# A change to a kernel

A Trainium2 kernel in Tile. Each change is traced through the code before it is run; then its result is given, and at the end why.

## The inputs

From the reference program:

~~~python
D_MODEL = 1024
BATCH = 1
SEQ = 512
DEPTH = 1
HEAD_DIM = 64
SWA_HEADS = 8
SWA_KV_HEADS = 2
SWA_GROUP = SWA_HEADS // SWA_KV_HEADS
WINDOW = 128
DIFF_HEADS = 4
DIFF_VDIM = 2 * HEAD_DIM
BLOCK = 128
D_FF = 2816
CONV_WIDTH = 3
RMS_EPS = 1e-6
NEG_INF = -1e30
SWA_Q = SWA_HEADS * HEAD_DIM
SWA_KV = SWA_KV_HEADS * HEAD_DIM
DIFF_QK = DIFF_HEADS * 2 * HEAD_DIM
DIFF_V = DIFF_HEADS * DIFF_VDIM
IN_COLS = SWA_Q + 2 * SWA_KV + 2 * DIFF_QK + DIFF_V + 2 * D_MODEL
kernel_name = "hybrid_swa_sink_diffattn_alibi_convffn_adaln"
_drawn_inputs = setup_inputs
def setup_inputs(seed: int = 0) -> dict:
    key = jax.random.key(seed)
    ks = jax.random.split(key, 20)
    nrm = lambda k, shape, s: jax.random.normal(k, shape, jnp.float32) * s
    D = D_MODEL
    return {
        "x": nrm(ks[0], (BATCH, SEQ, D), 1.0),
        "c": nrm(ks[1], (BATCH, D), 1.0),
        "w_ada": nrm(ks[2], (DEPTH, D, 6 * D), 0.5 * D ** -0.5),
        "b_ada": nrm(ks[3], (DEPTH, 6 * D), 0.02),
        "norm1_g": 1.0 + nrm(ks[4], (DEPTH, D), 0.02),
        "w_in": nrm(ks[5], (DEPTH, D, IN_COLS), D ** -0.5),
        "swa_sinks": nrm(ks[6], (DEPTH, SWA_HEADS), 1.0),
        "diff_lambda": nrm(ks[7], (DEPTH, 4, HEAD_DIM), 0.1),
        "diff_subln_g": 1.0 + nrm(ks[8], (DEPTH, DIFF_VDIM), 0.02),
        "w_branch_swa": nrm(ks[9], (DEPTH, SWA_Q, D), SWA_Q ** -0.5),
        "w_branch_diff": nrm(ks[10], (DEPTH, DIFF_V, D), DIFF_V ** -0.5),
        "w_out": nrm(ks[11], (DEPTH, D, D), D ** -0.5),
        "norm2_g": 1.0 + nrm(ks[12], (DEPTH, D), 0.02),
        "w_up": nrm(ks[13], (DEPTH, D, 2 * D_FF), D ** -0.5),
        "conv_w": nrm(ks[14], (DEPTH, CONV_WIDTH, D_FF), CONV_WIDTH ** -0.5),
        "conv_b": nrm(ks[15], (DEPTH, D_FF), 0.02),
        "w_down": nrm(ks[16], (DEPTH, D_FF, D), D_FF ** -0.5),
        "final_g": 1.0 + nrm(ks[17], (D,), 0.02),
    }
def setup_inputs(seed=0):
    import zlib
    import numpy as np
    out = dict(_drawn_inputs(seed))
    spreads = {}
    factors = {'norm1_g': 8.0,
     'swa_sinks': 100.505,
     'diff_lambda': 3.973,
     'diff_subln_g': 27.309,
     'norm2_g': 8.0,
     'conv_b': 22.233,
     'final_g': 24.826}
    for name, (base, spread) in spreads.items():
        noise = np.random.default_rng([zlib.crc32(name.encode()), seed]).standard_normal(out[name].shape)
        drawn = base * np.exp(spread * noise) if base else spread * noise
        out[name] = __import__('jax').numpy.asarray(drawn.astype(out[name].dtype))
    for name, factor in factors.items():
        out[name] = (out[name] * factor).astype(out[name].dtype)
    return out
~~~

## The kernel

This version passes the check below. Parts that the changes do not touch are left out, as marked.

~~~python
from contextlib import ExitStack
import concourse.bass as bass
import concourse.tile as tile
from concourse import mybir
from concourse.masks import make_identity
from concourse._compat import with_exitstack
F32 = mybir.dt.float32
F32R = mybir.dt.float32r
AF = mybir.ActivationFunctionType
ALU = mybir.AluOpType
PSUM = bass.MemoryType.PSUM
P = 128
D = 1024
S = 512
KT = D // P
NT = S // P
DFF = 2816
FT = DFF // P
EPS = 1e-6
NEG = -1e30
LAM_INIT = 0.2
SWA_PAIRS = 4
# ... lines 23 to 28 stand in the diff
COL_QD = 768
COL_KD = 1280
COL_VD = 1792
COL_GA = 2304
COL_GD = 3328
@with_exitstack
def kernel_body(
    ctx: ExitStack,
    tc: tile.TileContext,
    x: bass.AP,
    c: bass.AP,
    w_ada: bass.AP,
    b_ada: bass.AP,
    norm1_g: bass.AP,
    w_in: bass.AP,
    swa_sinks: bass.AP,
    diff_lambda: bass.AP,
    diff_subln_g: bass.AP,
    w_branch_swa: bass.AP,
    w_branch_diff: bass.AP,
    w_out: bass.AP,
    norm2_g: bass.AP,
    w_up: bass.AP,
    conv_w: bass.AP,
    conv_b: bass.AP,
    w_down: bass.AP,
    final_g: bass.AP,
    out: bass.AP,
):
    nc = tc.nc
    xd, wada, win, wout, wup, wdown = x[0], w_ada[0], w_in[0], w_out[0], w_up[0], w_down[0]
    wba, wbd, od = w_branch_swa[0], w_branch_diff[0], out[0]
    def pool(name, bufs=1, space=None, stack=ctx):
        kw = {} if space is None else {"space": space}
        return stack.enter_context(tc.tile_pool(name=name, bufs=bufs, reuse_waits="tile", **kw))
    cpool = pool("const")
    big = pool("big")
    wp = pool("w")
    ps = pool("ps", space=PSUM)
    def bank(tag, bufs, shape, name, dt=F32):
        return ps.tile(shape, dt, tag=tag, bufs=bufs, name=name)
    def fbank(name):
        return bank("f", 2, [P, S], name)
    def sbank(name, shape=(P, S)):
        return bank("s", 3, list(shape), name)
    def tbank(name, shape=(P, S)):
        return bank("t", 2, list(shape), name)
    def vbank(name):
        return bank("v", 1, [P, S], name)
    def raw_tile(shape, name):
        return wp.tile(shape, F32, tag="raw", bufs=4, name=name)
    def split_pair(raw, shape, name):
        hi = wp.tile(shape, F32R, tag="whi", bufs=WB, name=name + "_h")
        lo = wp.tile(shape, F32R, tag="wlo", bufs=WB, name=name + "_l")
        split(hi, lo, raw)
        return hi, lo
    def split(hi, lo, src):
        nc.scalar.copy(hi, src)
        nc.vector.tensor_sub(lo, src, hi.bitcast(F32))
    def mm3(o, lh, ll, rh, rl, start, stop):
        nc.tensor.matmul(o, lh, rh, start=start, stop=False)
        nc.tensor.matmul(o, lh, rl, start=False, stop=False)
        nc.tensor.matmul(o, ll, rh, start=False, stop=stop)
    def mm3_rows(groups):
        for a, b, start, stop in ((0, 0, True, False), (0, 1, False, False), (1, 0, False, True)):
            for o, lhs, rhs in groups:
                nc.tensor.matmul(o, lhs[a], rhs[b], start=start, stop=stop)
    ident = cpool.tile([P, P], F32, name="ident")
    make_identity(nc, ident)
    ones = cpool.tile([P, P], F32, name="ones")
    nc.gpsimd.memset(ones, 1.0)
    warm = cpool.tile([P, 1], F32, name="warm")
    nc.vector.memset(warm, 0.0)
    nc.scalar.activation(warm, warm, AF.Exp)
    onesr = cpool.tile([P, P], F32R, name="onesr")
    nc.vector.tensor_copy(onesr, ones)
# ... lines 105 to 110 left out
    dsw = cpool.tile([P, 256], F32, name="dsw")
    nc.gpsimd.iota(dsw, [[1, 256]], base=-128, channel_multiplier=-1, allow_small_or_imprecise_dtypes=True)
    nc.gpsimd.affine_select(dsw, dsw, [[-1, 256]], ALU.is_ge, NEG, base=128, channel_multiplier=1)
    nc.gpsimd.affine_select(dsw, dsw, [[1, 256]], ALU.is_gt, NEG, base=0, channel_multiplier=-1)
    ddf = cpool.tile([P, 512], F32, name="ddf")
    nc.gpsimd.iota(ddf, [[1, 512]], base=-384, channel_multiplier=-1, allow_small_or_imprecise_dtypes=True)
    nc.gpsimd.affine_select(ddf, ddf, [[-1, 512]], ALU.is_ge, NEG, base=384, channel_multiplier=1)
# ... lines 118 to 121 left out
    nc.scalar.dma_start(rows[0:16, :], b_ada[0, 0 : 2 * D].rearrange("(a p) -> a p", p=P))
# ... lines 123 to 125 left out
    sink = cpool.tile([P, 8], F32, name="sink")
    lamv = cpool.tile([P, 4, 64], F32, name="lamv")
    pc8 = tbank("pc8", (P, 8))
    nc.tensor.transpose(pc8, crow8, ident[:8, :8])
    def rstd_start(ssq, n, d, wpool, plus=None):
        ms = wpool.tile([P, n], F32, tag="rs_a", bufs=3, name="ms")
        if plus is None:
            nc.vector.tensor_scalar(ms, ssq, 1.0 / d, EPS, ALU.mult, ALU.add)
        else:
            nc.vector.scalar_tensor_tensor(ms, ssq, 1.0 / d, plus, ALU.mult, ALU.add)
# ... lines 136 to 138 left out
    def rstd_end(dst, ms, r0, n, wpool):
        t = wpool.tile([P, n], F32, tag="rs_b", bufs=3, name="rt")
        if n == 1:
            nc.vector.scalar_tensor_tensor(t, r0, r0, ms, ALU.mult, ALU.mult)
# ... lines 143 to 145 left out
        nc.vector.scalar_tensor_tensor(dst, t, -3.0, r0, ALU.add, ALU.mult)
    def rstd_m2(dst, ssq, n, d, wpool, plus=None):
        rstd_end(dst, *rstd_start(ssq, n, d, wpool, plus), n, wpool)
    hTh = big.tile([P, KT, S], F32R, tag="hTh", name="hTh")
    hTl = big.tile([P, KT, S], F32R, tag="hTl", name="hTl")
    p1 = ExitStack()
    pp = pool("p1", stack=p1)
    xn = pp.tile([P, NT, D], F32, name="xn")
    groups = ((0,), (1,), (2, 3), (4, 5), (6, 7))
    adaw, w0 = {}, {}
    def load_ada(g):
        k, m = g[0], len(g)
        aw = pp.tile([P, 2, KT, m * P], F32, tag="adaw", bufs=2, name=f"adaw{k}")
        for j, base in ((0, D), (1, 0)):
# ... lines 160 to 164 left out
    for t in range(NT):
        nc.sync.dma_start(xn[:, t], xd[t * P : (t + 1) * P, :])
    for g in groups:
        if g[0]:
            load_ada(g)
        for k in g:
            r = raw_tile([P, 768], f"w0_{k}")
            nc.sync.dma_start(r, win[k * P : (k + 1) * P, 0:768])
            w0[k] = r
    nc.sync.dma_start(sink, swa_sinks[0].partition_broadcast(P))
# ... lines 175 to 179 left out
    acc6 = [fbank("a0"), fbank("a1"), sbank("a2"), sbank("a3"), sbank("a4"), vbank("a5")]
    man = ExitStack()
    man.enter_context(tc.manual_schedule(engines={nc.vector.engine, nc.scalar.engine, nc.tensor.engine}))
    cs = cpool.tile([P, 8], F32, name="cs")
    nc.scalar.activation(cs, pc8, AF.Exp, scale=-1.0)
    nc.vector.tensor_scalar_add(cs, cs, 1.0)
# ... lines 186 to 195 left out
    ac, mods, wts = {}, {}, {}
    def ac_ops(gi, lo, hi):
        g = groups[gi]
        if lo == 0:
            ac[gi] = [pp.tile([P, 2, len(g) * P], F32, tag=f"ac{b}", bufs=2, name=f"ac{gi}_{b}") for b in range(2)]
# ... lines 201 to 209 left out
    def modulate(gi):
        for i, k in enumerate(groups[gi]):
            pa = tbank(f"pa{k}", (P, 2))
            for j in range(2):
                nc.tensor.matmul(
                    pa[:, j : j + 1], ac[gi][0][:, j, i * P : (i + 1) * P], ones[:, 0:1], start=True, stop=True
                )
            m = pp.tile([P, 2], F32, tag="mod", bufs=3, name=f"mod{k}")
            nc.vector.scalar_tensor_tensor(
                m[:, 0:1], pa[:, 0:1], bsc1[:, k : k + 1], n1g[:, k : k + 1], ALU.add, ALU.mult
# ... lines 220 to 222 left out
    def w0_views(k):
        wh, wl = wts[k]
        return [
            a.rearrange(f, **n)
            for a, f, n in (
                (w0[k][:, 0:512], "p (a i d) -> p i a d", dict(a=2, i=4)),
                (wh[:, 0:512], "p (i a d) -> p i a d", dict(i=4, a=2)),
                (wl[:, 0:512], "p (i a d) -> p i a d", dict(i=4, a=2)),
            )
        ]
    def split_hi(k):
        pl, nb = (wp, WB) if k % 2 == 0 else (pp, 2)
        wh = pl.tile([P, 768], F32R, tag="whi", bufs=nb, name=f"w0h{k}")
        wl = pl.tile([P, 768], F32R, tag="wlo", bufs=nb, name=f"w0l{k}")
        wts[k] = (wh, wl)
        rq, wq, lq = w0_views(k)
        nc.scalar.copy(wq, rq)
        nc.scalar.copy(wh[:, 512:768], w0[k][:, 512:768])
    def split_lo(k):
        wh, wl = wts[k]
        rq, wq, lq = w0_views(k)
        nc.vector.tensor_tensor(lq, rq, wq.bitcast(F32), ALU.subtract)
        nc.vector.tensor_sub(wl[:, 512:768], w0[k][:, 512:768], wh[:, 512:768].bitcast(F32))
    hfs = {}
    def h_tile(k):
        pt = tbank(f"xt{k}")
        for t in range(NT):
            nc.tensor.transpose(pt[:, t * P : (t + 1) * P], xn[:, t, k * P : (k + 1) * P], ident)
        hf = pp.tile([P, S], F32, tag="hf", bufs=2, name=f"hf{k}")
        nc.scalar.activation(hf, pt, AF.Identity, bias=mods[k][:, 1:2], scale=mods[k][:, 0:1])
        nc.scalar.copy(hTh[:, k], hf)
        hfs[k] = hf
    def h_low(k):
        nc.vector.tensor_sub(hTl[:, k], hfs[k], hTh[:, k].bitcast(F32))
    def mm_k(k, tiles=range(6)):
        wh, wl = wts[k]
        for i in tiles:
            sl = slice(i * P, (i + 1) * P)
            mm3(acc6[i], wh[:, sl], wl[:, sl], hTh[:, k], hTl[:, k], k == 0, k == KT - 1)
    def keep_warm(n):
        for i in range(n):
            nc.tensor.matmul(acc6[5][:, :P], ident, ones, start=True, stop=True)
    keep_warm(WARM)
    ac_ops(0, 0, KT)
    rst = pp.tile([P, NT], F32, name="rst")
    half = [None] * NT
    def stat(t):
        sq = pp.tile([P, D], F32, tag="sq", bufs=1, name=f"sq{t}")
        ss = pp.tile([P, 1], F32, tag="ss", bufs=4, name=f"ss{t}")
        nc.scalar.activation(sq, xn[:, t], AF.Square, accum_out=ss)
        half[t] = rstd_start(ss, 1, D, pp)
# ... lines 274 to 277 left out
    pt0 = tbank("xt0")
    def turn(t):
        nc.tensor.transpose(pt0[:, t * P : (t + 1) * P], xn[:, t, 0:P], ident)
    for t in range(NT):
        stat(t)
        if t:
            normalise(t - 1)
            turn(t - 1)
# ... lines 286 to 289 left out
    normalise(NT - 1)
    turn(NT - 1)
    hf0 = pp.tile([P, S], F32, tag="hf", bufs=2, name="hf0")
    nc.scalar.activation(hTh[:, 0], pt0, AF.Identity, bias=mods[0][:, 1:2], scale=mods[0][:, 0:1])
    nc.scalar.activation(hf0, pt0, AF.Identity, bias=mods[0][:, 1:2], scale=mods[0][:, 0:1])
    hfs[0] = hf0
    split_lo(0)
    for t in range(NT):
        nc.scalar.activation(xn[:, t, HEAD:], xn[:, t, HEAD:], AF.Copy, scale=rst[:, t : t + 1])
    h_low(0)
    for gi, g in enumerate(groups):
# ... lines 301 to 306 left out
        if nxt:
            ac_ops(gi + 1, 4, KT)
# ... lines 309 to 311 left out
        if gi == 0:
            wh, wl = wts[0]
            for lhs, rhs, start in ((wh, hTh, True), (wl, hTh, False), (wh, hTl, False)):
# ... lines 315 to 324 left out
    man.close()
    p1.close()
    at = ExitStack()
    ap = pool("att", stack=at)
    qa = big.tile([P, 4, 2, S], F32R, tag="qa", name="qa")
    kva = big.tile([P, 4096], F32R, tag="kva", name="kva")
    ka = kva[:, 0:1024].rearrange("p (a b) -> p a b", a=2)
    va = kva[:, 1024:3072].rearrange("p (a b d) -> p a b d", a=2, b=4)
    outa = big.tile([P, 2, 4, S], F32R, tag="outa", name="outa")
    def evac(hi, lo, src, scale=None):
        if scale is None:
            nc.scalar.copy(hi, src)
            nc.vector.tensor_sub(lo, src, hi.bitcast(F32))
        else:
            nc.scalar.activation(hi, src, AF.Copy, scale=scale)
            nc.vector.scalar_tensor_tensor(lo, src, scale, hi.bitcast(F32), ALU.mult, ALU.subtract)
    for i in range(4):
        evac(qa[:, i, 0], qa[:, i, 1], acc6[i], qsc[:, i : i + 1])
    evac(ka[:, 0], ka[:, 1], acc6[4])
    vT = ap.tile([P, S], F32, tag="tmp", bufs=2, name="vaT")
    nc.scalar.copy(vT, acc6[5])
    nc.gpsimd.memset(va.bitcast(F32), 0.0)
    pv = tbank("pva")
    for t in range(NT):
        nc.tensor.transpose(pv[:, t * P : (t + 1) * P], vT[:, t * P : (t + 1) * P], ident)
    pv3 = pv.rearrange("p (t d) -> p t d", t=NT)
    for a, cc in ((0, 0), (64, 192)):
        evac(va[:, 0, :, cc : cc + 64], va[:, 1, :, cc : cc + 64], pv3[:, :, a : a + 64])
    lp = cpool.tile([P, 2, 64], F32, name="lp")
    ls = cpool.tile([P, 2], F32, name="ls")
    nlam = cpool.tile([P, 1], F32, name="nlam")
    nc.vector.tensor_mul(lp, lamv[:, 0:4:2], lamv[:, 1:4:2])
    nc.vector.reduce_sum(ls, lp, axis=mybir.AxisListType.X)
    nc.scalar.activation(ls, ls, AF.Exp)
    nc.vector.tensor_sub(nlam, ls[:, 1:2], ls[:, 0:1])
    nc.vector.tensor_scalar_add(nlam, nlam, -LAM_INIT)
    nsink = cpool.tile([P, 8], F32, name="nsink")
    nc.vector.tensor_scalar_mul(nsink, sink, -1.0)
    def load_cols(src, col, name):
        r = raw_tile([P, KT, P], name)
        nc.sync.dma_start(r, src[:, col : col + P].rearrange("(a p) n -> p a n", p=P))
        return split_pair(r, [P, KT, P], name)
    def proj(o, wts, rh, rl, sl=slice(0, S)):
# ... lines 368 to 430 stand in the diff
                mm3(
                    o[:, kb * P : kb * P + w],
                    va[:, 0, kb, vs], va[:, 1, kb, vs],
                    ph[:, kb * 256 : kb * 256 + w], pl[:, kb * 256 : kb * 256 + w],
# ... lines 435 to 502 stand in the diff
            mm3(
                o[:, q0:], t[:, 4, k * P : (k + 1) * P], t[:, 5, k * P : (k + 1) * P],
                aTh[:, k * AW + q0 : k * AW + 512], aTl[:, k * AW + q0 : k * AW + 512],
                k == 0, k == NT - 1,
            )
        sq = ap.tile([P, S], F32, tag="tmp", bufs=2, name=f"sq{h}")
# ... lines 509 to 527 stand in the diff
        for k in range(0, KT, 2):
# ... lines 529 to 616 stand in the diff
    g1b = bp.tile([P, D], F32, name="g1b")
    brow(g1b, mod_rows[0])
    nc.vector.tensor_scalar_mul(g1b, g1b, 0.5)
    m2 = bp.tile([24, P], F32, name="m2")
    nc.gpsimd.dma_start(m2[0:16, :], mod_rows[1:3].rearrange("r (a p) -> (r a) p", p=P))
    nc.gpsimd.dma_start(m2[16:24, :], norm2_g[0].rearrange("(a p) -> a p", p=P))
    pm2 = tbank("pm2", (P, 24))
    nc.tensor.transpose(pm2, m2, ident[:24, :24])
    c2 = bp.tile([P, 24], F32, name="c2")
    nc.vector.tensor_copy(c2, pm2)
    s2c, a2c = c2[:, 0:8], c2[:, 8:16]
    nc.vector.scalar_tensor_tensor(a2c, a2c, 1.0, c2[:, 16:24], ALU.add, ALU.mult)
    nc.vector.tensor_scalar_mul(a2c, a2c, -0.5)
    x1 = big.tile([P, NT, D], F32, tag="qa", name="x1")
    for t in range(NT):
        nc.sync.dma_start(x1[:, t], xd[t * P : (t + 1) * P, :])
    def eight(name):
        return [
            [tbank(name + "0"), tbank(name + "1")],
            [fbank(name + "2"), fbank(name + "3")],
            [sbank(name + "4"), sbank(name + "5")],
            [sbank(name + "6"), vbank(name + "7")],
        ]
    def load_rows(src, k, name, gate):
        r = raw_tile([P, D], name)
        nc.sync.dma_start(r, src[k * P : (k + 1) * P, :])
        nc.vector.tensor_mul(r, r, gate)
        return split_pair(r, [P, D], name)
    def tok_proj(acc, lh, ll, wts, nk, done, half_done=None):
        def step(k, t, hfs=(0, 1)):
            wh, wl = wts[k]
            a = lh(k)[:, t * P : (t + 1) * P]
            b = ll(k)[:, t * P : (t + 1) * P]
            for hf in hfs:
                sl = slice(hf * S, (hf + 1) * S)
                nc.tensor.matmul(acc[t][hf], a, wh[:, sl], start=k == 0, stop=False)
                nc.tensor.matmul(acc[t][hf], a, wl[:, sl], start=False, stop=False)
            for hf in hfs:
                sl = slice(hf * S, (hf + 1) * S)
                nc.tensor.matmul(acc[t][hf], b, wh[:, sl], start=False, stop=k == nk - 1)
        for k in range(nk - TAIL):
            for t in range(NT):
                step(k, t)
        for t in range(NT):
            for hfs in ((0,), (1,)) if t == NT - 1 else ((0, 1),):
                for k in range(nk - TAIL, nk):
# ... lines 663 to 666 left out
    h2h = big.tile([P, KT, S], F32R, tag="hTh", name="h2h")
    h2l = big.tile([P, KT, S], F32R, tag="hTl", name="h2l")
    oacc = eight("oc")
    wo = [load_rows(wout, k, f"wo{k}", g1b) for k in range(KT)]
    def add_and_stat(acc, dst, x, wpool, name):
        ss = []
        for hf in range(2):
            sl = slice(hf * S, (hf + 1) * S)
            nc.vector.tensor_add(dst[:, sl], x[:, sl], acc[hf])
            sq = wpool.tile([P, S], F32, tag="sq2", bufs=1, name=f"sq{name}{hf}")
            s1 = wpool.tile([P, 1], F32, tag="ss2", bufs=6, name=f"ss{name}{hf}")
            nc.scalar.activation(sq, dst[:, sl], AF.Square, accum_out=s1)
            if hf == 0:
                nc.vector.tensor_scalar(s1, s1, 1.0 / D, EPS, ALU.mult, ALU.add)
            ss.append(s1)
        rs = wpool.tile([P, 1], F32, tag="rs2", bufs=4, name=f"rs{name}")
        rstd_m2(rs, ss[1], 1, D, wpool, plus=ss[0])
        return rs
    xns = []
    def after_out(t):
        rs = add_and_stat(oacc[t], x1[:, t], x1[:, t], bp, f"o{t}")
        xt = bp.tile([P, D], F32, tag="xt", bufs=4, name=f"xnb{t}")
        nc.vector.tensor_scalar_mul(xt, x1[:, t], rs)
        xns.append(xt)
        if t % 2 == 0:
            return
        ts2 = slice((t - 1) * P, (t + 1) * P)
        for g in range(4):
            tp = tbank(f"th{t}_{g}", (P, 2, 256))
            for kk in range(2):
                for u in range(2):
                    nc.tensor.transpose(
                        tp[:, kk, u * P : (u + 1) * P], xns[t - 1 + u][:, (2 * g + kk) * P : (2 * g + kk + 1) * P], ident
                    )
            hf = bp.tile([P, 2, 256], F32, tag="h2f", bufs=2, name=f"h2f{t}_{g}")
            for kk in range(2):
                k = 2 * g + kk
                nc.scalar.activation(hf[:, kk], tp[:, kk], AF.Identity, bias=s2c[:, k : k + 1], scale=a2c[:, k : k + 1])
            split(h2h[:, 2 * g : 2 * g + 2, ts2], h2l[:, 2 * g : 2 * g + 2, ts2], hf)
    tok_proj(oacc, lambda k: mgh[:, k], lambda k: mgl[:, k], wo, KT, after_out)
    br.close()
    ff = ExitStack()
    fp = pool("ff", stack=ff)
    gT = fp.tile([P, FT, S], F32, name="gT")
    g2b = fp.tile([P, D], F32, name="g2b")
    fgb = fp.tile([P, D], F32, name="fgb")
    brow(g2b, mod_rows[3])
    brow(fgb, final_g)
    nc.vector.tensor_scalar_mul(fgb, fgb, -0.5)
    pcv = tbank("pcv", (P, 88))
    nc.tensor.transpose(pcv, crow, ident[:88, :88])
# ... lines 718 to 720 left out
    def glu(j, pA, pG):
        cc = fp.tile([P, S], F32, tag="cc", bufs=2, name=f"cc{j}")
        nc.scalar.activation(cc, pA, AF.Identity, bias=cv[:, 66 + j : 67 + j], scale=cv[:, 44 + j : 45 + j])
        nc.vector.scalar_tensor_tensor(cc[:, 1:], pA[:, : S - 1], cv[:, 22 + j : 23 + j], cc[:, 1:], ALU.mult, ALU.add)
        nc.vector.scalar_tensor_tensor(cc[:, 2:], pA[:, : S - 2], cv[:, j : j + 1], cc[:, 2:], ALU.mult, ALU.add)
        nc.scalar.activation(cc, cc, AF.Gelu)
        nc.vector.tensor_mul(gT[:, j], cc, pG)
    for j in range(FT):
        fb = fbank if j % 2 == 0 else sbank
        pA, pG = fb(f"ua{j}"), fb(f"ug{j}")
        if j < 2:
            early = big.tile([P, 2, 2, KT, P], F32R, tag=("kva", "outa")[j], name=f"early{j}")
            pair = []
            for m in range(2):
                r = raw_tile([P, KT, P], f"wu{j}{m}")
                c0 = m * DFF + j * P
                nc.sync.dma_start(r, wup[:, c0 : c0 + P].rearrange("(a p) n -> p a n", p=P))
                split(early[:, m, 0], early[:, m, 1], r)
                pair.append((early[:, m, 0], early[:, m, 1]))
            wa, wg = pair
        else:
            wa = load_cols(wup, j * P, f"wua{j}")
            wg = load_cols(wup, DFF + j * P, f"wug{j}")
        ups.append((pA, pG, wa, wg))
        if j == 0:
            continue
        if j == 1:
            for sl in (slice(0, 256), slice(256, 512)):
                for qA, qG, ua, ug in ups:
                    proj(qA, ua, h2h, h2l, sl)
                    proj(qG, ug, h2h, h2l, sl)
            glu(0, *ups[0][:2])
            glu(1, *ups[1][:2])
        else:
            proj(pA, wa, h2h, h2l)
            proj(pG, wg, h2h, h2l)
            glu(j, pA, pG)
    dacc = eight("dc")
    gs, wd = [], []
    for k in range(FT):
        wd.append(load_rows(wdown, k, f"wd{k}", g2b))
        gh = fp.tile([P, S], F32R, tag="gh", bufs=3, name=f"gh{k}")
        gl = fp.tile([P, S], F32R, tag="gl", bufs=3, name=f"gl{k}")
        split(gh, gl, gT[:, k])
        gs.append((gh, gl))
    ys, parts = {}, {}
    def add_half(t, hf):
        if hf == 0:
            ys[t] = fp.tile([P, D], F32, tag="y", bufs=2, name=f"y{t}")
        sl = slice(hf * S, (hf + 1) * S)
        nc.vector.tensor_add(ys[t][:, sl], x1[:, t, sl], dacc[t][hf])
        sq = fp.tile([P, S], F32, tag="sq2", bufs=1, name=f"sqd{t}{hf}")
# ... lines 773 to 782 left out
    def finish(t):
        rs = fp.tile([P, 1], F32, tag="rs2", bufs=4, name=f"rsd{t}")
        rstd_end(rs, *parts[t], 1, fp)
        for hf in range(2):
# ... lines 787 to 818 left out
def kernel(**inputs):
# ... lines 820 to 824 left out
    for name in _INS:
        a = _np.ascontiguousarray(inputs[name])
        arrays[f"in_{name}_dram"] = a
        args.append(nc.dram_tensor(f"in_{name}_dram", a.shape, mybir.dt.from_np(a.dtype), kind="ExternalInput").ap())
    for i, (shape, dtype) in enumerate(_OUTS):
        dt = mybir.dt.from_np(_np.dtype(dtype))
        args.append(nc.dram_tensor(f"out_{i}_dram", shape, dt, kind="ExternalOutput").ap())
# ... lines 832 to 835 left out
~~~

## The check

Each version is built for the chip and then run in the instruction-level simulator with its race detector on. The run must end, and the outputs must be finite and agree with the reference within bounds. A version can fail by a data race, a semaphore race, a deadlock, NaN or inf, wrong values, a read of memory that it has not written, or a refusal by the build. The simulator fills memory that was never written with NaN and refuses most reads of bytes that still belong to an earlier tile. Tile gives a tile its slot at its first write; tiles of one tag take their slots in the order in which the code first writes them, while other ready work may be reordered; a deadlock over slots is found when the kernel is built.

## Change 1, to the kernel above

~~~diff
--- before.py
+++ after.py
@@ -23,6 +23,8 @@
 DIFF_HEADS = 4
 WB = 3
 HP = 100000
+ST = 6
+ADA_LAG = 4
 WARM = 14
 COL_KA = 512
 COL_VA = 640
@@ -368,63 +370,106 @@
         wh, wl = wts
         for k in range(KT):
             mm3(o[:, sl], wh[:, k], wl[:, k], rh[:, k, sl], rl[:, k, sl], k == 0, k == KT - 1)
-    def swa_pair(i):
-        sls = [2.0 ** -(i + 1), 2.0 ** -(i + 5)]
-        mx = ap.tile([P, 2, NT], F32, tag="mx", bufs=2, name=f"mx{i}")
-        nm = ap.tile([P, 2, NT], F32, tag="nm", bufs=2, name=f"nm{i}")
-        lsum = ap.tile([P, 2, NT], F32, tag="lsum", bufs=2, name=f"lsum{i}")
-        es = ap.tile([P, 2, NT], F32, tag="es", bufs=2, name=f"es{i}")
-        sb = [ap.tile([P, 2, 256], F32, tag="st", bufs=6, name=f"st{i}_{n}") for n in range(NT)]
-        for n0 in (0, 2):
-            sps = [sbank(f"sw{i}_{n0}_{j}", (P, 2, 256)) for j in range(2)]
-            for n in (n0, n0 + 1):
-                w = P if n == 0 else 2 * P
-                k0 = max(0, n - 1) * P
-                qs, ks = slice(n * P, (n + 1) * P), slice(k0, k0 + w)
-                mm3_rows([
-                    (
-                        sps[j][:, n - n0, :w],
-                        [qa[64 * j : 64 * j + 64, i, b, qs] for b in range(2)],
-                        [ka[64 * j : 64 * j + 64, b, ks] for b in range(2)],
-                    )
-                    for j in range(2)
-                ])
-                for j in range(2):
-                    nc.vector.tensor_tensor_reduce(
-                        sb[n][:, j, :w], sps[j][:, n - n0, :w], dsw[:, 256 - w : 256], 1.0, -3e38, ALU.add, ALU.max,
-                        mx[:, j, n : n + 1],
-                    )
+    man = ExitStack()
+    man.enter_context(tc.manual_schedule(engines={nc.tensor.engine}))
+    units, loaded, later = [], [], []
+    current = []
+    def prefetch():
+        while units and len(loaded) < 2:
+            load, run = units.pop(0)
+            loaded.append((load(), run))
+    def fill(n):
+        for _ in range(n):
+            if not current:
+                prefetch()
+                if not loaded:
+                    return
+                wts, run = loaded.pop(0)
+                current.append(run(wts))
+                prefetch()
+            try:
+                next(current[0])
+            except StopIteration:
+                current.clear()
+            for e in list(later):
+                e[0] -= 1
+                if e[0] <= 0:
+                    later.remove(e)
+                    e[1]()
+    def after(n, fn):
+        later.append([n, fn])
+    def steps(o, wts, rhs, nk, k0=0, cl=slice(0, P)):
+        wh, wl = wts
+        for k in range(nk):
+            mm3(o, wh[:, k, cl], wl[:, k, cl], rhs[0][k0 + k], rhs[1][k0 + k], k == 0, k == nk - 1)
+            if k % 2 == 1 and k < nk - 1:
+                yield
+    hT = ([hTh[:, k] for k in range(KT)], [hTl[:, k] for k in range(KT)])
+    class Pair:
+        pass
+    def swa_scores(i, n0):
+        if n0 == 0:
+            c = pairs[i] = Pair()
+            c.mx, c.nm, c.lsum, c.es = (
+                ap.tile([P, 2, NT], F32, tag=t, bufs=2, name=f"{t}{i}") for t in ("mx", "nm", "lsum", "es")
+            )
+            c.sb = [ap.tile([P, 2, P], F32, tag="st0", bufs=2, name=f"st{i}_0")]
+            c.sb += [ap.tile([P, 2, 256], F32, tag="st", bufs=ST, name=f"st{i}_{n}") for n in range(1, NT)]
+            c.pT = []
+        c = pairs[i]
+        sps = [sbank(f"sw{i}_{n0}_{j}", (P, 2, 256)) for j in range(2)]
+        for n in (n0, n0 + 1):
+            w = P if n == 0 else 2 * P
+            k0 = max(0, n - 1) * P
+            qs, ks = slice(n * P, (n + 1) * P), slice(k0, k0 + w)
+            mm3_rows([
+                (
+                    sps[j][:, n - n0, :w],
+                    [qa[64 * j : 64 * j + 64, i, b, qs] for b in range(2)],
+                    [ka[64 * j : 64 * j + 64, b, ks] for b in range(2)],
+                )
+                for j in range(2)
+            ])
+            for j in range(2):
+                nc.vector.tensor_tensor_reduce(
+                    c.sb[n][:, j, :w], sps[j][:, n - n0, :w], dsw[:, 256 - w : 256], 1.0, -3e38, ALU.add, ALU.max,
+                    c.mx[:, j, n : n + 1],
+                )
+        if n0 == 0:
+            return
         for j in range(2):
             h = i + 4 * j
-            nc.vector.tensor_scalar(nm[:, j], mx[:, j], -sls[j], nsink[:, h : h + 1], ALU.mult, ALU.min)
-            nc.scalar.activation(es[:, j], nm[:, j], AF.Exp, bias=sink[:, h : h + 1])
+            slope = 2.0 ** -(h + 1)
+            nc.vector.tensor_scalar(c.nm[:, j], c.mx[:, j], -slope, nsink[:, h : h + 1], ALU.mult, ALU.min)
+            nc.scalar.activation(c.es[:, j], c.nm[:, j], AF.Exp, bias=sink[:, h : h + 1])
             for n in range(NT):
                 w = P if n == 0 else 2 * P
                 nc.scalar.activation(
-                    sb[n][:, j, :w], sb[n][:, j, :w], AF.Exp, bias=nm[:, j, n : n + 1], scale=sls[j],
-                    accum_out=lsum[:, j, n : n + 1],
+                    c.sb[n][:, j, :w], c.sb[n][:, j, :w], AF.Exp, bias=c.nm[:, j, n : n + 1], scale=slope,
+                    accum_out=c.lsum[:, j, n : n + 1],
                 )
-        nc.vector.tensor_add(lsum, lsum, es)
-        nc.vector.reciprocal(lsum, lsum)
-        pT = []
-        for j in range(2):
-            ph = ap.tile([P, 1024], F32R, tag="aTh", bufs=2, name=f"pTh{i}_{j}")
-            pl = ap.tile([P, 1024], F32R, tag="aTl", bufs=2, name=f"pTl{i}_{j}")
+            nc.vector.tensor_add(c.lsum[:, j], c.lsum[:, j], c.es[:, j])
+            nc.vector.reciprocal(c.lsum[:, j], c.lsum[:, j])
             for n in range(NT):
                 w = P if n == 0 else 2 * P
-                nc.vector.tensor_scalar_mul(sb[n][:, j, :w], sb[n][:, j, :w], lsum[:, j, n : n + 1])
-            for b in range(2):
-                wb = 512 if b == 0 else 384
-                tp = tbank(f"tp{i}_{j}_{b}")
-                for m in range(wb // P):
-                    kb, n = 2 * b + m // 2, 2 * b + m // 2 + m % 2
-                    off = (kb - max(0, n - 1)) * P
-                    nc.tensor.transpose(tp[:, m * P : (m + 1) * P], sb[n][:, j, off : off + P], ident)
-                evac(ph[:, b * 512 : b * 512 + wb], pl[:, b * 512 : b * 512 + wb], tp[:, :wb])
-            pT.append((ph, pl))
+                nc.vector.tensor_scalar_mul(c.sb[n][:, j, :w], c.sb[n][:, j, :w], c.lsum[:, j, n : n + 1])
+    def swa_transpose(i, j):
+        c = pairs[i]
+        ph = ap.tile([P, 1024], F32R, tag="aTh", bufs=2, name=f"pTh{i}_{j}")
+        pl = ap.tile([P, 1024], F32R, tag="aTl", bufs=2, name=f"pTl{i}_{j}")
+        for b in range(2):
+            wb = 512 if b == 0 else 384
+            tp = tbank(f"tp{i}_{j}_{b}")
+            for m in range(wb // P):
+                kb, n = 2 * b + m // 2, 2 * b + m // 2 + m % 2
+                off = (kb - max(0, n - 1)) * P
+                nc.tensor.transpose(tp[:, m * P : (m + 1) * P], c.sb[n][:, j, off : off + P], ident)
+            evac(ph[:, b * 512 : b * 512 + wb], pl[:, b * 512 : b * 512 + wb], tp[:, :wb])
+        c.pT.append((ph, pl))
+    def swa_values(i):
         o = vbank(f"oa{i}")
         for j in range(2):
-            ph, pl = pT[j]
+            ph, pl = pairs[i].pT[j]
             vs = slice(P * j, P * j + P)
             for kb in (0, 2, 1, 3):
                 w = P if kb == 3 else 2 * P
@@ -435,68 +480,78 @@
                     j == 0 and kb == 0, j == 1 and kb == 3,
                 )
         evac(outa[:, 0, i], outa[:, 1, i], o)
-    def diff_proj(h):
-        t = ap.tile([P, 6, S], F32R, tag="qkv", bufs=2, name=f"qkv{h}")
-        pq = fbank(f"pq{h}")
-        proj(pq, load_cols(win, COL_QD + h * P, f"wq{h}"), hTh, hTl)
-        evac(t[:, 0], t[:, 1], pq, 2.0 ** (2 * h - 1))
-        pk = fbank(f"pk{h}")
-        proj(pk, load_cols(win, COL_KD + h * P, f"wk{h}"), hTh, hTl)
-        evac(t[:, 2], t[:, 3], pk)
-        pw = fbank(f"pw{h}")
-        proj(pw, load_cols(win, COL_VD + h * P, f"wv{h}"), hTh, hTl)
-        vT = ap.tile([P, S], F32, tag="tmp", bufs=2, name=f"vT{h}")
-        nc.scalar.copy(vT, pw)
-        pv = tbank(f"pv{h}")
-        for k in range(NT):
-            nc.tensor.transpose(pv[:, k * P : (k + 1) * P], vT[:, k * P : (k + 1) * P], ident)
-        evac(t[:, 4], t[:, 5], pv)
-        return t
+    heads = {}
+    def add_head(h):
+        def q(wts):
+            t = heads[h] = ap.tile([P, 6, S], F32R, tag="qkv", bufs=2, name=f"qkv{h}")
+            o = fbank(f"pq{h}")
+            yield from steps(o, wts, hT, KT)
+            evac(t[:, 0], t[:, 1], o, 2.0 ** (2 * h - 1))
+        def k(wts):
+            t = heads[h]
+            o = fbank(f"pk{h}")
+            yield from steps(o, wts, hT, KT)
+            evac(t[:, 2], t[:, 3], o)
+        def v(wts):
+            t = heads[h]
+            o = fbank(f"pw{h}")
+            yield from steps(o, wts, hT, KT)
+            vT = ap.tile([P, S], F32, tag="tmp", bufs=2, name=f"vT{h}")
+            nc.scalar.copy(vT, o)
+            def turn():
+                pv = tbank(f"pv{h}")
+                for m in range(NT):
+                    nc.tensor.transpose(pv[:, m * P : (m + 1) * P], vT[:, m * P : (m + 1) * P], ident)
+                evac(t[:, 4], t[:, 5], pv)
+            after(2, turn)
+        for run, col in ((q, COL_QD), (k, COL_KD), (v, COL_VD)):
+            units.append((lambda col=col: load_cols(win, col + h * P, f"w{col}_{h}"), run))
     AW = 384
-    def diff_head(h, t, outd):
+    def diff_scores(s):
+        h, n = divmod(s, NT)
+        t = heads[h]
         slope = 2.0 ** (-2 * (h + 1))
-        aTh = ap.tile([P, 1664], F32R, tag="aTh", bufs=2, name=f"aTh{h}")
-        aTl = ap.tile([P, 1664], F32R, tag="aTl", bufs=2, name=f"aTl{h}")
-        for n in range(NT):
-            w = (n + 1) * P
-            dl = ddf[:, 512 - w : 512]
-            if n == 0:
-                first = [sbank(f"sd{h}_{m}", (P, 2, 256)) for m in range(2)]
-            sps = [first[m][:, n, :w] if n < 2 else sbank(f"sd{h}_{n}_{m}")[:, :w] for m in range(2)]
-            mx = ap.tile([P, 2], F32, tag="dmx", bufs=3, name=f"dmx{h}_{n}")
-            lsum = ap.tile([P, 2], F32, tag="dls", bufs=3, name=f"dls{h}_{n}")
-            pm = []
-            mm3_rows([
-                (
-                    sps[m],
-                    [t[64 * m : 64 * m + 64, b, n * P : (n + 1) * P] for b in range(2)],
-                    [t[64 * m : 64 * m + 64, 2 + b, :w] for b in range(2)],
-                )
-                for m in range(2)
-            ])
-            for m in range(2):
-                st = ap.tile([P, w], F32, tag="st", bufs=6, name=f"sd{h}_{n}_{m}")
-                nc.vector.tensor_tensor_reduce(
-                    st, sps[m], dl, 1.0, -3e38, ALU.add, ALU.max, mx[:, m : m + 1]
-                )
-                pm.append(st)
-            nc.vector.tensor_scalar_mul(mx, mx, -slope)
-            for m in range(2):
-                nc.scalar.activation(
-                    pm[m], pm[m], AF.Exp, bias=mx[:, m : m + 1], scale=slope, accum_out=lsum[:, m : m + 1]
-                )
-            nc.vector.reciprocal(lsum, lsum)
-            nc.vector.tensor_mul(lsum[:, 1:2], lsum[:, 1:2], nlam)
-            nc.vector.tensor_scalar_mul(pm[1], pm[1], lsum[:, 1:2])
-            nc.vector.scalar_tensor_tensor(pm[0], pm[0], lsum[:, 0:1], pm[1], ALU.mult, ALU.add)
-            tp = tbank(f"td{h}_{n}")
-            for k in range(n + 1):
-                nc.tensor.transpose(tp[:, k * P : (k + 1) * P], pm[0][:, k * P : (k + 1) * P], ident)
-            blk = slice(n, 4 * n + 1, 3)
-            evac(
-                aTh.rearrange("p (b q) -> p b q", q=P)[:, blk], aTl.rearrange("p (b q) -> p b q", q=P)[:, blk],
-                tp[:, : (n + 1) * P].rearrange("p (k q) -> p k q", q=P),
+        w = (n + 1) * P
+        dl = ddf[:, 512 - w : 512]
+        if n == 0:
+            firsts[h] = [sbank(f"sd{h}_{m}", (P, 2, 256)) for m in range(2)]
+        sps = [firsts[h][m][:, n, :w] if n < 2 else sbank(f"sd{h}_{n}_{m}")[:, :w] for m in range(2)]
+        mx = ap.tile([P, 2], F32, tag="dmx", bufs=3, name=f"dmx{h}_{n}")
+        lsum = ap.tile([P, 2], F32, tag="dls", bufs=3, name=f"dls{h}_{n}")
+        pm = []
+        mm3_rows([
+            (
+                sps[m],
+                [t[64 * m : 64 * m + 64, b, n * P : (n + 1) * P] for b in range(2)],
+                [t[64 * m : 64 * m + 64, 2 + b, :w] for b in range(2)],
             )
+            for m in range(2)
+        ])
+        for m in range(2):
+            st = ap.tile([P, w], F32, tag="st", bufs=ST, name=f"sd{h}_{n}_{m}")
+            nc.vector.tensor_tensor_reduce(st, sps[m], dl, 1.0, -3e38, ALU.add, ALU.max, mx[:, m : m + 1])
+            pm.append(st)
+        nc.vector.tensor_scalar_mul(mx, mx, -slope)
+        for m in range(2):
+            nc.scalar.activation(
+                pm[m], pm[m], AF.Exp, bias=mx[:, m : m + 1], scale=slope, accum_out=lsum[:, m : m + 1]
+            )
+        nc.vector.reciprocal(lsum, lsum)
+        nc.vector.tensor_mul(lsum[:, 1:2], lsum[:, 1:2], nlam)
+        nc.vector.tensor_scalar_mul(pm[1], pm[1], lsum[:, 1:2])
+        nc.vector.scalar_tensor_tensor(pm[0], pm[0], lsum[:, 0:1], pm[1], ALU.mult, ALU.add)
+        probs[s] = pm[0]
+    def diff_transpose(s):
+        h, n = divmod(s, NT)
+        if n == 0:
+            aTs[h] = [ap.tile([P, 1664], F32R, tag=g, bufs=2, name=f"{g}{h}") for g in ("aTh", "aTl")]
+        tp = tbank(f"td{h}_{n}")
+        for k in range(n + 1):
+            nc.tensor.transpose(tp[:, k * P : (k + 1) * P], probs[s][:, k * P : (k + 1) * P], ident)
+        hi, lo = (a.rearrange("p (b q) -> p b q", q=P)[:, n : 4 * n + 1 : 3] for a in aTs[h])
+        evac(hi, lo, tp[:, : (n + 1) * P].rearrange("p (k q) -> p k q", q=P))
+    def diff_values(h):
+        t, (aTh, aTl) = heads[h], aTs[h]
         o = vbank(f"od{h}")
         for k in range(NT):
             q0 = k * P
@@ -509,19 +564,23 @@
         of = ap.tile([P, S], F32, tag="of", bufs=2, name=f"of{h}")
         nc.scalar.activation(sq, o, AF.Square)
         nc.scalar.activation(of, o, AF.Copy, scale=sublnc)
-        pss = tbank(f"pss{h}", (P, NT))
-        for n in range(NT):
-            nc.tensor.matmul(pss[:, n : n + 1], sq[:, n * P : (n + 1) * P], ones[:, 0:1], start=True, stop=True)
-        rs = ap.tile([P, NT], F32, tag="drs", bufs=2, name=f"drs{h}")
-        rstd_m2(rs, pss, NT, P, ap)
-        rb = tbank(f"rb{h}")
-        for n in range(NT):
-            nc.tensor.transpose(rb[:, n * P : (n + 1) * P], rs[:, n : n + 1].to_broadcast([P, P]), ident)
-        nc.vector.tensor_mul(of, of, rb)
-        split(outd[:, 0, h], outd[:, 1, h], of)
+        def stats():
+            pss = tbank(f"pss{h}", (P, NT))
+            for n in range(NT):
+                nc.tensor.matmul(pss[:, n : n + 1], sq[:, n * P : (n + 1) * P], ones[:, 0:1], start=True, stop=True)
+            rs = ap.tile([P, NT], F32, tag="drs", bufs=2, name=f"drs{h}")
+            rstd_m2(rs, pss, NT, P, ap)
+            def spread():
+                rb = tbank(f"rb{h}")
+                for n in range(NT):
+                    nc.tensor.transpose(rb[:, n * P : (n + 1) * P], rs[:, n : n + 1].to_broadcast([P, P]), ident)
+                nc.vector.tensor_mul(of, of, rb)
+                split(outd[:, 0, h], outd[:, 1, h], of)
+            after(3, spread)
+        after(2, stats)
     mod_rows = tc.dram_tile([4, D], F32, name="mod_rows")
-    def ada_row(idx, j, hf):
-        c0 = j * D + hf * S
+    def ada_row(idx, hf):
+        c0 = (2 + idx) * D + hf * S
         ac = ap.tile([P, S], F32, tag="arow", bufs=1, name=f"arow{idx}{hf}")
         nc.gpsimd.memset(ac, 0.0)
         nc.gpsimd.dma_start(ac[0:1, :], b_ada[0:1, c0 : c0 + S])
@@ -529,88 +588,136 @@
             r = raw_tile([P, 2, S], f"ra{idx}{hf}_{k}")
             nc.sync.dma_start(r, wada[k * P : (k + 2) * P, c0 : c0 + S].rearrange("(a p) n -> p a n", p=P))
             with tc.high_priority(offset=HP):
-              for a in range(2):
-                nc.vector.scalar_tensor_tensor(ac, r[:, a], cs[:, k + a : k + a + 1], ac, ALU.mult, ALU.add)
+                for a in range(2):
+                    nc.vector.scalar_tensor_tensor(ac, r[:, a], cs[:, k + a : k + a + 1], ac, ALU.mult, ALU.add)
         ah = ap.tile([P, S], F32R, tag="arh", bufs=1, name=f"arh{idx}{hf}")
         al = ap.tile([P, S], F32R, tag="arl", bufs=1, name=f"arl{idx}{hf}")
         split(ah, al, ac)
-        pr = tbank(f"pr{idx}{hf}")
-        nc.tensor.matmul(pr, onesr, ah, start=True, stop=False)
-        nc.tensor.matmul(pr, onesr, al, start=False, stop=True)
-        row = ap.tile([1, S], F32, tag="mrow", bufs=1, name=f"mrow{idx}{hf}")
-        nc.scalar.copy(row, pr[0:1, :])
-        nc.gpsimd.dma_start(mod_rows[idx : idx + 1, hf * S : (hf + 1) * S], row)
+        def spread():
+            pr = tbank(f"pr{idx}{hf}")
+            nc.tensor.matmul(pr, onesr, ah, start=True, stop=False)
+            nc.tensor.matmul(pr, onesr, al, start=False, stop=True)
+            nc.scalar.copy(ac[0:1, :], pr[0:1, :])
+            nc.gpsimd.dma_start(mod_rows[idx : idx + 1, hf * S : (hf + 1) * S], ac[0:1, :])
+        after(ADA_LAG, spread)
+    pair_w = {}
+    def add_gate_a(j):
+        def gate(wts):
+            o = fbank(f"pga{j}")
+            yield from steps(o, wts, hT, KT)
+            nc.scalar.activation(ta[:, j], o, AF.Tanh, scale=0.5)
+        def load():
+            if j % 2 == 0:
+                r = raw_tile([P, 4, 2 * P], f"wba{j}")
+                for a in range(2):
+                    nc.sync.dma_start(
+                        r[64 * a : 64 * a + 64],
+                        wba[256 * a : 256 * a + 256, j * P : (j + 2) * P].rearrange("(i p) n -> p i n", p=64),
+                    )
+                pair_w["a"] = split_pair(r, [P, 4, 2 * P], f"wba{j}")
+            return pair_w["a"]
+        def branch(wts):
+            o = fbank(f"pA{j}")
+            rhs = [[outa[:, b, k] for k in range(4)] for b in range(2)]
+            yield from steps(o, wts, rhs, 4, cl=slice(j % 2 * P, j % 2 * P + P))
+            nc.vector.scalar_tensor_tensor(ta[:, j], ta[:, j], 1.0, o, ALU.add, ALU.mult)
+        units.append((lambda: load_cols(win, COL_GA + j * P, f"wga{j}"), gate))
+        units.append((load, branch))
+    pairs, firsts, probs, aTs = {}, {}, {}, {}
+    ada = [(idx, hf) for idx in range(4) for hf in range(2)]
+    add_head(0)
+    add_head(1)
+    fill(2)
+    swa_scores(0, 0)
+    fill(1)
+    swa_scores(0, 2)
+    fill(1)
     for i in range(SWA_PAIRS):
-        swa_pair(i)
-    heads = []
-    for h in range(2):
-        heads.append(diff_proj(h))
-        ada_row(0, 2, h)
+        if i + 1 < SWA_PAIRS:
+            swa_scores(i + 1, 0)
+            fill(1)
+            swa_scores(i + 1, 2)
+        fill(1)
+        if ada and i > 0:
+            ada_row(*ada.pop(0))
+        swa_transpose(i, 0)
+        fill(1)
+        swa_transpose(i, 1)
+        fill(2)
+        swa_values(i)
+    while units or loaded or current:
+        fill(1)
     outd = big.tile([P, 2, 4, S], F32R, tag="kva", name="outd")
     ta = big.tile([P, KT, S], F32, tag="qa", name="ta")
-    ada_left = [(1, 3, 0), (1, 3, 1), (2, 4, 0), (2, 4, 1), (3, 5, 0), (3, 5, 1)]
-    wa_pair = []
-    def gate_a(j):
-        pg = fbank(f"pga{j}")
-        proj(pg, load_cols(win, COL_GA + j * P, f"wga{j}"), hTh, hTl)
-        nc.scalar.activation(ta[:, j], pg, AF.Tanh, scale=0.5)
-        if j % 2 == 0:
-            r = raw_tile([P, 4, 2 * P], f"wba{j}")
-            for a in range(2):
-                nc.sync.dma_start(
-                    r[64 * a : 64 * a + 64],
-                    wba[256 * a : 256 * a + 256, j * P : (j + 2) * P].rearrange("(i p) n -> p i n", p=64),
-                )
-            wa_pair[:] = split_pair(r, [P, 4, 2 * P], f"wba{j}")
-        wh, wl = wa_pair
-        pA = fbank(f"pA{j}")
-        cl = slice(j % 2 * P, j % 2 * P + P)
-        for k in range(4):
-            mm3(pA, wh[:, k, cl], wl[:, k, cl], outa[:, 0, k], outa[:, 1, k], k == 0, k == 3)
-        nc.vector.scalar_tensor_tensor(ta[:, j], ta[:, j], 1.0, pA, ALU.add, ALU.mult)
-    for h in range(DIFF_HEADS):
-        diff_head(h, heads[h], outd)
-        gate_a(2 * h)
-        ada_row(*ada_left[h])
-        gate_a(2 * h + 1)
-        if h + 2 < DIFF_HEADS:
-            heads.append(diff_proj(h + 2))
-        if h + 4 < 6:
-            ada_row(*ada_left[h + 4])
+    for j in range(2):
+        add_gate_a(j)
+    diff_scores(0)
+    for s in range(4 * DIFF_HEADS):
+        h, n = divmod(s, NT)
+        if n == 0 and 0 < h < 3:
+            add_head(h + 1)
+        elif s == 12:
+            add_gate_a(2)
+            add_gate_a(3)
+        if n == 1 and ada:
+            ada_row(*ada.pop(0))
+        if s + 1 < 4 * DIFF_HEADS:
+            diff_scores(s + 1)
+        fill(1)
+        diff_transpose(s)
+        fill(1)
+        if n == 0 and h:
+            diff_values(h - 1)
+        fill(1)
+    for j in range(4, KT):
+        add_gate_a(j)
+    fill(1)
+    diff_values(DIFF_HEADS - 1)
+    while ada:
+        fill(6)
+        ada_row(*ada.pop(0))
+    while units or loaded or current or later:
+        fill(1)
     at.close()
     br = ExitStack()
     bp = pool("br", stack=br)
     mgh = bp.tile([P, KT, S], F32R, name="mgh")
     mgl = bp.tile([P, KT, S], F32R, name="mgl")
-    tds, wd_pair = [], []
-    def gate_d(j):
-        pg = fbank(f"pgd{j}")
-        proj(pg, load_cols(win, COL_GD + j * P, f"wgd{j}"), hTh, hTl)
-        td = bp.tile([P, S], F32, tag="td", bufs=3, name=f"td{j}")
-        nc.scalar.activation(td, pg, AF.Tanh, scale=0.5)
-        tds.append(td)
-    def merge(j):
-        if j % 2 == 0:
-            r = raw_tile([P, 4, 2 * P], f"wbd{j}")
-            nc.sync.dma_start(r, wbd[:, j * P : (j + 2) * P].rearrange("(i p) n -> p i n", p=P))
-            wh = bp.tile([P, 4, 2 * P], F32R, tag="wbh", bufs=1, name=f"wbdh{j}")
-            wl = bp.tile([P, 4, 2 * P], F32R, tag="wbl", bufs=1, name=f"wbdl{j}")
-            split(wh, wl, r)
-            wd_pair[:] = wh, wl
-        wh, wl = wd_pair
-        pB = sbank(f"pB{j}")
-        cl = slice(j % 2 * P, j % 2 * P + P)
-        for k in range(4):
-            mm3(pB, wh[:, k, cl], wl[:, k, cl], outd[:, 0, k], outd[:, 1, k], k == 0, k == 3)
-        td = tds[j]
-        nc.vector.scalar_tensor_tensor(td, td, 1.0, pB, ALU.add, ALU.mult)
-        nc.vector.tensor_add(td, td, ta[:, j])
-        split(mgh[:, j], mgl[:, j], td)
+    tds = {}
+    def add_gate_d(j):
+        def gate(wts):
+            o = fbank(f"pgd{j}")
+            yield from steps(o, wts, hT, KT)
+            tds[j] = bp.tile([P, S], F32, tag="td", bufs=3, name=f"td{j}")
+            nc.scalar.activation(tds[j], o, AF.Tanh, scale=0.5)
+        units.append((lambda: load_cols(win, COL_GD + j * P, f"wgd{j}"), gate))
+    def add_merge(j):
+        def load():
+            if j % 2 == 0:
+                r = raw_tile([P, 4, 2 * P], f"wbd{j}")
+                nc.sync.dma_start(r, wbd[:, j * P : (j + 2) * P].rearrange("(i p) n -> p i n", p=P))
+                wh = bp.tile([P, 4, 2 * P], F32R, tag="wbh", bufs=1, name=f"wbdh{j}")
+                wl = bp.tile([P, 4, 2 * P], F32R, tag="wbl", bufs=1, name=f"wbdl{j}")
+                split(wh, wl, r)
+                pair_w["d"] = wh, wl
+            return pair_w["d"]
+        def branch(wts):
+            o = sbank(f"pB{j}")
+            rhs = [[outd[:, b, k] for k in range(4)] for b in range(2)]
+            yield from steps(o, wts, rhs, 4, cl=slice(j % 2 * P, j % 2 * P + P))
+            td = tds[j]
+            nc.vector.scalar_tensor_tensor(td, td, 1.0, o, ALU.add, ALU.mult)
+            nc.vector.tensor_add(td, td, ta[:, j])
+            split(mgh[:, j], mgl[:, j], td)
+        units.append((load, branch))
     for j in range(KT):
-        gate_d(j)
+        add_gate_d(j)
         if j:
-            merge(j - 1)
-    merge(KT - 1)
+            add_merge(j - 1)
+    add_merge(KT - 1)
+    while units or loaded or current:
+        fill(1)
+    man.close()
     def brow(dst, src):
         nc.gpsimd.dma_start(dst, src.partition_broadcast(P))
     TAIL = 3
~~~

### Trace

1. Hunks in order.
 - Constants `ST = 6` and `ADA_LAG = 4` are new.
 - A second `manual_schedule` fixes only the tensor queue to code order, and a `fill`/`later` machine interleaves generators.
 - `swa_pair` splits into scores, transpose and values. Tag "st0" (2 bufs) is new, and "st" holds three tiles per pair.
 - `diff_proj` and `diff_head` split likewise (tags qkv, aTh, aTl, tmp, of; banks f, s, t, v).
 - `ada_row` defers its matmuls and drops "mrow".
 - `gate_a`, `gate_d` and `merge` become units with prefetched weights (whi, wlo, wbh, wbl, raw).
 - New drive loops follow. `outd` still takes "kva" and `ta` still takes "qa".

2. Steps per unit. `steps` yields at k = 1, 3, 5 for nk = 8 and ends on the fourth `next`, so a projection costs 4 fills. With nk = 4 it yields once, so a branch costs 2. A head is 12 and a gate with its branch is 6. The finishing fill also runs the `later` loop, because `StopIteration` is caught before it.

3. Can the Python loop run for ever? `fill` returns at `if not loaded: return` before any countdown, so `while units or loaded or current or later` would never end if `later` outlived the units. This needs exact counts.
 - Heads 0 and 1 give 24 steps.
 - Fills are 2+1+1 = 4, then 5 each for i = 0, 1, 2, then 4 for i = 3. That makes 23, and the `while` adds 1. No fill is empty.
 - Head 1's `turn` was registered on the last fill and counted down to 1 there. It fires at the first fill of s = 0.

4. Diff loop: 3 fills per s, 48 in all. Supply is gates 0,1 = 12 (s 0..3), head 2 = 12 (s 4..7), head 3 = 12 (s 8..11) and gates 2,3 = 12 (s 12..15). It matches exactly. Afterwards gates 4..7 give 24.
 - `ada` has 8 entries: i = 1, 2, 3 pop three, s = 1, 5, 9, 13 pop four, and one is left.
 - Tail: `fill(1)`, then `diff_values(3)`, then `fill(6)`. `stats` fires on the second of the six and `spread` on the fifth.
 - The last `ada_row` is registered with 7 steps used and fires at step 11 of 24. `later` is empty well before the units end, so the loop closes and nothing touches `ap` after `at.close()`.

5. Are heads ready when read? `diff_scores(8)` is called at s = 7 before its fills, when 9 fills of head 2 have run. q evacuates at 4 and k at 8, so `t[:, 0:4]` is written. v ends at fill 12, and `turn` fires in the first fill of s = 8. `diff_values(2)` comes at s = 12. Head 3 follows the same count for `diff_scores(12)` at s = 11, and its `turn` fires at s = 12, before `diff_values(3)`.

6. Slot cycles on "qkv" (2). Head 2's first write is q's `evac`, at the fourth fill of the block (s = 5). Head 0's last reader, `diff_values(0)`, sits in s = 4 before the third fill. On the fixed tensor queue the reader precedes the work that needs the slot. Head 3 against head 1: s = 9 against s = 8.

7. "aTh"/"aTl" (2): `pTh{i}_0` and `pTh{i}_1` are read by `swa_values(i)` before `swa_transpose(i+1, 0)`. For diff, aT2 is first written at s = 8, and aT0's reads were at s = 4.

8. "st" (6): scores of pair i+1 come before transposes of pair i, so 3+3 tiles are live; pair i+2 is scored only after pair i's transposes. "st0" holds two likewise. In diff, s and s+1 hold 4. mx, nm, lsum and es with two slots cover two pairs.

9. The block-0 tile shrank to `[P, 2, P]`. Its offsets: n = 0 occurs only with kb = 0, off = 0, so columns 0..127 are read and w = 128 was written. For n = 1, offsets are 0 and 128 of 256. Every transposed column was written, so no NaN comes from here. Slope `2.0 ** -(h + 1)` with h = i + 4j equals the old list.

10. PSUM. The s tag has 3 banks: `firsts` holds two over two score calls, and the third call waits only for vector reductions whose operands are earlier. t has two banks, each freed by scalar or vector reads that need nothing later from the tensor queue. v has one: `od{h}` is freed by two scalar activations into tmp and of. tmp users around s = 8 are vT2 (end of s = 7, turned at s = 8) and sq1 (s = 8 after two fills), and vT3 and sq2 follow the same count at s = 12, so two slots suffice there. f alternates, each drained at a unit's end.

11. Interleaving in open accumulation. A unit pauses with its f bank half summed while scores, transposes or `pss` matmuls run. Those target s, t or v banks. The Trainium skill's PSUM page says a group-opening matmul clears written-bits only in its own 2 KiB bank, so the paused sum keeps its bits. Row-paired score groups write `sps[0]` and `sps[1]`, separate tiles and therefore separate banks.

12. ada spacing: arow, arh and arl have one slot each. Would a new `ada_row` precede the old spread? From i = 1 to i = 2 there are 1+2+1+1 = 5 fills. From i = 2 to i = 3 there are 1+2+1 = 4, just enough, and the spread fires inside `fill(1)` before the call. After i = 3, 3+1 = 4, so it fires in the `while`. In the s loop calls are 12 apart. The four raw slots used by an ada are therefore never held behind a later tensor instruction.

13. `ac[0:1, :]` is overwritten from `pr` after both matmuls, which need ah and al, themselves made from `ac`. The outgoing DMA reads it, and the next memset is a new tile waiting on that DMA. `c0 = (2 + idx) * D + hf * S` gives old j = 2..5.

14. Weight slots (3). With b5 current, `load` for b6 is traced before b5's matmuls. Each queued tuple keeps its own tiles, so reassigning `pair_w["a"]` harms nothing.

15. Is "wbh" with one slot a cycle? m2's split is traced before m1's matmuls read wbdh0. The split must wait for m1; m1 needs only wbdh0, outd and an s bank. The tensor queue has m1 before g3 and m2, and g3's weights have other slots. The wait runs one way, so this does not deadlock. td (3): j-1 and j are live when merge j-1 runs.

16. `outd` is first written by spread for head 0, after all va reads; `ta` by gate 0, after all qa reads. Space: st0 adds 2 × 1024 = 2048 bytes, and mrow removed 512 × 4 = 2048. The net is zero.

17. `at.close()` happens while `man` is open. The printed lines show nothing that ties a pool's end to that context, and its behaviour there remains unproven.

18. Weighing: no certain fault was found. The riskiest new access is m2's early write of the single "wbh" slot, closed by m1 preceding m2 in the fixed tensor order; next is the exact ada spacing at i = 3, closed by `fill(1)` ahead of `ada_row`. The remaining risk is a slot deadlock at build. The forecast is a pass.

Verdict before the run: it passes the check (chance of passing: 84 in 100).

### Result

The version passed the check.

## Why change 1 passed

A near version deadlocked:

~~~text
DeadlockException: Deadlock detected!
Tile arow10_1332 (needed by I-1333, InstMemset from kernel.py::584) is waiting for a slot of tag 'arow' of pool 'att' (bufs=1); all of that tag's slots are held by arow01_1225.
Tile st1_1_782 (needed by I-801, InstCustomDveAnt from kernel.py::433) is waiting for a slot of tag 'st' of pool 'att' (bufs=5); all of that tag's slots are held by st0_0_699, st0_1_700, st0_2_701, st0_3_702, st1_0_781.
Tile sw1_2_1_817 (needed by I-819, InstMatmult from kernel.py::97) is waiting for a slot of tag 's' of pool 'ps' (bufs=3); all of that tag's slots are held by sw1_0_0_785, sw1_0_1_786, sw1_2_0_816.
[cut]
~~~

From that version to this one:

~~~diff
--- before.py
+++ after.py
@@ -24,6 +24,6 @@
 WB = 3
 HP = 100000
-ST = 5
-ADA_LAG = 12
+ST = 6
+ADA_LAG = 4
 WARM = 14
 COL_KA = 512
@@ -414,5 +414,6 @@
                 ap.tile([P, 2, NT], F32, tag=t, bufs=2, name=f"{t}{i}") for t in ("mx", "nm", "lsum", "es")
             )
-            c.sb = [ap.tile([P, 2, 256], F32, tag="st", bufs=ST, name=f"st{i}_{n}") for n in range(NT)]
+            c.sb = [ap.tile([P, 2, P], F32, tag="st0", bufs=2, name=f"st{i}_0")]
+            c.sb += [ap.tile([P, 2, 256], F32, tag="st", bufs=ST, name=f"st{i}_{n}") for n in range(1, NT)]
             c.pT = []
         c = pairs[i]
@@ -597,7 +598,6 @@
             nc.tensor.matmul(pr, onesr, ah, start=True, stop=False)
             nc.tensor.matmul(pr, onesr, al, start=False, stop=True)
-            row = ap.tile([1, S], F32, tag="mrow", bufs=1, name=f"mrow{idx}{hf}")
-            nc.scalar.copy(row, pr[0:1, :])
-            nc.gpsimd.dma_start(mod_rows[idx : idx + 1, hf * S : (hf + 1) * S], row)
+            nc.scalar.copy(ac[0:1, :], pr[0:1, :])
+            nc.gpsimd.dma_start(mod_rows[idx : idx + 1, hf * S : (hf + 1) * S], ac[0:1, :])
         after(ADA_LAG, spread)
     pair_w = {}
~~~

Rule: a tile waits for a slot of its tag until every access to a holder has run, and `manual_schedule` keeps the tensor queue in code order. The easiest break is `swa_scores(i + 1, 0)` standing before `swa_transpose(i, 0)`. Pair i's score tiles stay held until transposes that come later on that queue, so for these slots it is enough that two pairs fit.

Here they do: `tag="st0", bufs=2` takes block 0, and `range(1, NT)` under `ST = 6` takes 3 + 3 tiles.

The near version kept four tiles per pair under `ST = 5`. The message shows st0_0 to st0_3 and st1_0 holding all five slots, with st1_1 waiting in the score reduction. So the block 1 halves of sw1_0_0 and sw1_0_1 stay unread and both banks stay held, sw1_2_0 takes the third s bank and sw1_2_1 waits. Pair 0's transposes, which would free the slots, stand behind that matmul: a cycle.

The arow10 line is likely downstream. With `ADA_LAG = 12` only 5 + 4 = 9 fills pass before the third `ada_row`, so the first spread is still untraced. It holds the one arh slot that arow01's split needs. Whether lag 12 deadlocks alone is not run. Now `ac` stays live through the spread, and lag 4 fits the shortest gap, 1 + 2 + 1 = 4 fills.

On a chip. No chip run of this version is shown, and a pass in the simulator leaves that open.

The trace in hindsight. The forecast was right. Step 8 decided it: 3 + 3 tiles in six st slots, and two in st0. Step 12 closed the arow side, with gaps of 5 and 4 fills against `ADA_LAG = 4`. Step 18 called the "wbh" slot the riskiest access, while the near run broke at st; its runner-up, the ada spacing, concerns the tag on the message's first line. The pass settles step 17's doubt about `at.close()` inside the open `man` for the build and simulator, and step 15's early write of "wbh". No step rested on left-out lines.

To carry over. When a change fixes one engine's order and issues the next pair's scores before the current pair's transposes, count the tiles of each tag held across both pairs against its slots, and count the steps before each deferred reader against the next use of its single-slot tile.
